# A change to a kernel

A Trainium2 kernel in raw Bass. Each change is traced through the code before it is run; then its result is given, and at the end why.

## The inputs

From the reference program:

~~~python
D_MODEL = 1024
BATCH = 1
SEQ = 512
DEPTH = 2
GRID_W = 64
CTX_LEN = 256
HEAD_DIM = 64
N_Q_HEADS = 8
N_KV_HEADS = 2
GQA_GROUP = N_Q_HEADS // N_KV_HEADS
ATTN_WIDTH = N_Q_HEADS * HEAD_DIM
KV_WIDTH = N_KV_HEADS * HEAD_DIM
CONV_GROUPS = 4
CONV_WIDTH = CONV_GROUPS * 64
CONV_K = 3
FOURIER_GROUPS = 4
FOURIER_GROUP_DIM = 64
FOURIER_WIDTH = FOURIER_GROUPS * FOURIER_GROUP_DIM
N_BRANCHES = 3
D_FF = 4 * D_MODEL
Q_BLOCK = 128
ROPE_THETA = 10000.0
ROPE_HALF = HEAD_DIM // 2
EPS = 1e-6
N_MOD = 6
OFF_B = 0
OFF_C = OFF_B + CONV_WIDTH
OFF_X = OFF_C + CONV_WIDTH
OFF_F = OFF_X + CONV_WIDTH
OFF_Q = OFF_F + FOURIER_WIDTH
OFF_K = OFF_Q + ATTN_WIDTH
OFF_V = OFF_K + KV_WIDTH
OFF_G = OFF_V + KV_WIDTH
IN_WIDTH = OFF_G + N_BRANCHES * D_MODEL
N_EVEN = (DEPTH + 1) // 2
N_ODD = DEPTH // 2
CONF_WIDTH = D_MODEL // 2
CONF_KERNEL = 31
LRU_WIDTH = D_MODEL // 2
LRU_HEADS = 8
LRU_HEAD_DIM = LRU_WIDTH // LRU_HEADS
LRU_CONV = 4
LRU_C = 8.0
AB_OUT = CONF_WIDTH + LRU_WIDTH
def setup_inputs(seed=0):
    out = dict(first_inputs(seed))
    for name, value in second_inputs(seed + 1).items():
        if name != "x":
            out[name + "_2"] = value
    return out
def setup_inputs(seed=0):
    import zlib
    import numpy as np
    out = dict(_drawn_inputs(seed))
    spreads = {}
    factors = {'ctx': 2.874,
     'g_q': 8.0,
     'g_k': 8.0,
     'conf_ln_b_2': 3.896,
     'lru_b_a_2': 22.341,
     'lru_b_x_2': 8.0}
    for name, (base, spread) in spreads.items():
        noise = np.random.default_rng([zlib.crc32(name.encode()), seed]).standard_normal(out[name].shape)
        drawn = base * np.exp(spread * noise) if base else spread * noise
        out[name] = __import__('jax').numpy.asarray(drawn.astype(out[name].dtype))
    for name, factor in factors.items():
        out[name] = (out[name] * factor).astype(out[name].dtype)
    return out
~~~

## The kernel

This version passes the check below. Parts that the changes do not touch are left out, as marked.

~~~python
from contextlib import ExitStack
import numpy as np
import concourse.bass as bass
from concourse import mybir
F32 = mybir.dt.float32
F32R = mybir.dt.float32r
ALU = mybir.AluOpType
ACT = mybir.ActivationFunctionType
AX_X = mybir.AxisListType.X
P = 128
D = 1024
KB = D // P
SEQ = 512
CTX = 256
DEPTH = 2
HEAD = 64
N_HEADS = 8
N_MOD = 6
FF = 4096
FF2 = 2816
EPS = 1e-6
R = 4
TILE = KB * P
LEAD = 3
FFN_GROUPS = ((0, 8), (8, 8), (16, 6))
FFN_TILES = sum(2 * n + KB for _, n in FFN_GROUPS)
# ... lines 27 to 33 stand in the diff
HEAD_BLOCKS = (Z_K, Z_Q, Z_Q + 1, Z_Q + 2, Z_Q + 3)
M_ORDER = (6, 7, 0, 1, 2, 3, 4, 5)
CONF_WIDTH = 31
PE_TAPS = tuple(range(1, 17))
DVE_TAPS = (0,) + tuple(range(17, CONF_WIDTH))
PAD = 16
# ... lines 40 to 43 left out
def fill_tiles(layer, stream):
    of, g0, n = HALF_GROUPS[layer, stream]
    out = []
    for i in range(16):
        out.append(("gate", i))
        for g in range(g0 + n * i // 16, g0 + n * (i + 1) // 16):
            out += [("mod", 2 * g), ("mod", 2 * g + 1)]
        if i % 4 == 3:
            out.append(("branch", i // 4))
    return out
def vector_columns():
    cols, at = {}, 0
    for name, n in (
        ("c", 8), ("c_ctx", 8), ("b_mod0", 48), ("b_mod1", 48),
# ... lines 58 to 68 left out
VCOL, N_VCOL = vector_columns()
def plan():
    steps, at = [], 0
    def add(kind, n, layer=0, stream="main"):
        nonlocal at
        steps.append((kind, layer, stream, at))
        at += n + 4 * MOD_GROUPS.get((kind, layer, stream), (0, 0, 0))[2]
    def block(layer, stream):
# ... lines 77 to 82 left out
        add("ff", 64, layer, stream)
        if layer == 0:
            add("roots", 0, 1, stream)
    add("mod", 0, 0)
    add("roots", 0, 0, "ctx")
    add("roots", 0, 0, "main")
    block(0, "ctx")
    block(0, "main")
    add("norm1", 0, 1, "ctx")
    add("z_kv", 2, 1, "ctx")
# ... lines 93 to 110 left out
def stream_tiles(w):
# ... lines 112 to 134 left out
        for kind, i in fill_tiles(layer, stream):
# ... lines 136 to 151 left out
    def ffn(gate, up, down):
        for first, n in FFN_GROUPS:
# ... lines 154 to 156 left out
            for m in range(KB):
# ... lines 158 to 160 left out
                out.append(t)
    for kind, layer, stream, at in plan()[0]:
        assert at == len(out), (kind, at, len(out))
        if (kind, layer, stream) in MOD_GROUPS:
            of, g0, n = MOD_GROUPS[kind, layer, stream]
            for g in range(g0, g0 + n):
                for kk in range(0, KB, 2):
                    part = w["w_mod"][of][kk * P:(kk + 2) * P, g * 512:(g + 1) * 512]
                    out.append(part.reshape(2, P, 512).transpose(1, 0, 2).reshape(P, TILE))
# ... lines 170 to 181 left out
        elif kind == "merge":
            cols(w["w_in"][layer], 14 * P + 2 * D, 8)
            for m in range(0, KB, 2):
                both = [w["w_attn_out"][layer][:, n * P:(n + 1) * P] for n in (m, m + 1)]
                out.append(np.concatenate(both).reshape(KB, P, P).transpose(1, 0, 2).reshape(P, TILE))
        elif kind == "w_o":
            cols(w["w_o"][layer], 0, 8)
        elif kind == "ff":
            for g in range(4):
                cols(w["w_ff1"][layer], g * D, 8)
                cols(w["w_ff2"][layer][g * D:(g + 1) * D], 0, 8)
        elif kind == "ab":
            m = w["ab_w_in_2"][0]
            cols(m, 12 * P, 4)
            for b in range(4):
                if b == 2:
                    out.append(lru_gates())
# ... lines 199 to 202 left out
            for b in range(4):
                for first in PE_TAPS[::8]:
# ... lines 205 to 207 left out
                    out.append(t.reshape(P, TILE))
# ... lines 209 to 212 left out
        elif kind == "ml_qk":
            cols(w["ml_w_in_2"][0], 0, 8)
            cols(w["ml_w_in_2"][0], D, 1)
        elif kind == "mlstm":
            for h in range(1, 8):
                cols(w["ml_w_in_2"][0], D + h * P, 1)
                cols(w["ml_w_in_2"][0], 2 * D + (h - 1) * P, 1)
            cols(w["ml_w_in_2"][0], 2 * D + 7 * P, 1)
        elif kind == "ml_gates":
            t = np.zeros((D, P), np.float32)
# ... lines 223 to 228 stand in the diff
    def put(name, v):
        at, n = VCOL[name]
        t[:, at:at + n] = np.asarray(v).reshape(n, P).T
    put("c", w["c"])
    put("c_ctx", w["c_ctx"])
    for i in range(2):
# ... lines 235 to 253 left out
    put("ml_b", np.concatenate([b[:D], b[2 * D:3 * D]]))
    gb = np.zeros(P, np.float32)
    gb[0:8], gb[32:40] = b[3 * D:3 * D + 8], b[3 * D + 8:]
# ... lines 257 to 277 left out
class Counts:
    def __init__(self):
        self.n, self.i, self.per, self.at = {}, None, {}, {}
    def now(self, sem, more=0):
        n = self.n.get(id(sem), 0) + more
        if self.i is not None and id(sem) in self.per:
            return self.i * self.per[id(sem)] + n
        assert self.i is None or n - more == self.at.get(id(sem), 0), "a count that changes in a loop"
        return n
    def next(self, sem, n=1):
        self.n[id(sem)] = self.n.get(id(sem), 0) + n
        return self.now(sem)
# ... lines 290 to 292 left out
    def leave(self, turns):
        for k, n in self.n.items():
            one = n - self.at.get(k, 0)
            assert one == self.per.get(k, 0), ("increments of one turn", one, self.per.get(k, 0))
            self.n[k] = self.at.get(k, 0) + turns * one
        self.i, self.per = None, {}
def build(nc, ws, vecs, mats, ropes, x_in, ctx_in, bv_in, out, upto=None):
    steps, n_tiles = plan()
    if upto is not None:
        n_tiles = steps[upto][3]
        steps = steps[:upto]
    with ExitStack() as stack:
        def sb(name, shape, dt=F32):
            return stack.enter_context(nc.sbuf_tensor(name, shape, dt))
        def sem(name):
            return stack.enter_context(nc.semaphore(name))
        raw = sb("raw", [P, R, TILE])
# ... lines 310 to 320 left out
        vec = sb("vec", [P, N_VCOL])
        mat = sb("mat", [P, 5 * P])
        mod = sb("mod", [P, DEPTH, N_MOD * KB, 2])
        gain = sb("gain", [P, DEPTH, 2, 2, KB])
        c_act = sb("c_act", [P, 16])
# ... lines 326 to 339 left out
        bank = [stack.enter_context(nc.psum_tensor(f"bank{i}", [P, SEQ], F32)) for i in range(4, 8)]
        ring = stack.enter_context(nc.psum_tensor("ring", [P, R, SEQ], F32))
        ones, ident, head_ones, rot = (mat[:, i * P:(i + 1) * P] for i in range(4))
# ... lines 343 to 362 left out
        loaded = [sem(f"loaded{i}") for i in range(R)]
# ... lines 364 to 369 left out
        w_ready = sem("w_ready")
        tile_done = sem("tile_done")
        post = sem("post")
        evac = sem("evac")
# ... lines 374 to 380 left out
        dve_own = sem("vector_own")
# ... lines 382 to 454 left out
        s_den = sem("denominator_ready")
        s_den_sq = sem("denominator_squared")
        s_total = sem("head_total_ready")
        s_acc = sem("squares_summed")
        s_rstd = sem("rstd_ready")
        s_rspread = sem("rstd_spread")
# ... lines 461 to 466 stand in the diff
        def length(stream):
            return SEQ if stream == "main" else CTX
        def x_of(stream):
            return x if stream == "main" else xc
        class ModGroups:
            def __init__(self, kind, layer, stream, first):
# ... lines 473 to 486 left out
        def summed_at(kind, layer, stream):
            return 0 if (kind, layer, stream) == ("roots", 0, "ctx") else 2
# ... lines 489 to 494 left out
        class Fill:
            def __init__(self, layer, stream, first, shares):
                self.first, self.T, self.layer, self.of = first, length(stream), layer, HALF_GROUPS[layer, stream][0]
# ... lines 498 to 500 left out
                def job(by):
                    n[by] += 1
                    self.reader.append((by, n[by]))
                due = None
                for t, (kind, i) in enumerate(self.tiles):
                    if kind != "mod" or i % 2 == 0:
                        self.job.append(len(self.reader))
                        for _ in range(4 if kind == "branch" else 1):
                            job("dve" if kind == "branch" else "act")
                    else:
                        self.job.append(self.job[-1])
# ... lines 512 to 515 left out
                    if kind == "mod" and i % 2:
                        due = i // 2
                assert due is None
                self.n_act, self.n_dve = n["act"], n["dve"]
                cost = {"gate": 8 * 3 * self.T, "branch": 8 * 3 * self.T, "mod": 8 * 256}
                total = sum(cost[kind] for kind, _ in self.tiles)
                self.ends, at = [0], 0
                for t, (kind, _) in enumerate(self.tiles):
                    for k in range(8):
                        at += cost[kind] / 8
                        while len(self.ends) < shares and at >= total * len(self.ends) / shares:
                            self.ends.append(8 * t + k + 1)
                self.ends.append(8 * len(self.tiles))
                assert len(self.ends) == shares + 1
            def share(self, i):
                return [divmod(s, 8) for s in range(self.ends[i], self.ends[i + 1])]
            def bank(self, job):
                return ring[:, 2 + job % 2, :self.T]
            def rows(self, half):
                return z[0:4, 15, half % 2 * 256:(half % 2 + 1) * 256]
# ... lines 536 to 543 left out
        def rows_read(fl, half):
            t = fl.tiles.index(("mod", 2 * half))
# ... lines 546 to 554 left out
        def head_root(n, w):
            return small[:, 8 * (n % 3):8 * (n % 3) + w]
        def head_rstd(n, w):
            return small[:, 24 + 8 * (n % 3):24 + 8 * (n % 3) + w]
        h_rstd = z[:, 10, :]
        def first_raw(u):
# ... lines 561 to 566 stand in the diff
            turn[0] = None
            if first + turns * size + LEAD > n_tiles:
                turns -= 1
            if turns > 1:
                with eng.Fori(0, turns, 1) as i:
                    C.enter(i, per or {})
                    turn[0] = i
                    for u in range(size):
                        body(first + u, u, i * size)
                    C.leave(turns)
                turn[0] = None
            else:
                turns = 0
            for u in range(turns * size, n):
                body(first + u, u, 0)
        def at(ap, block, off):
            if isinstance(off, int):
                return ap[:, block, :]
            return ap[:, bass.ds(off + block, 1), :].rearrange("p o n -> p (o n)")
        @block.sync
        def _(sp):
            sp.dma_start(vec[:, :], vecs).then_inc(s_vec, 16)
            sp.dma_start(raw[:, 0, :], ws[0]).then_inc(loaded[0], 16)
            sp.dma_start(mat[:, :], mats).then_inc(s_mat, 16)
            for t in range(1, R):
                sp.dma_start(raw[:, t, :], ws[t]).then_inc(loaded[t], 16)
            sp.dma_start(xc[:, :, :], ctx_in.rearrange("(k p) t -> p k t", p=P)).then_inc(s_ctx, 16)
# ... lines 594 to 608 stand in the diff
        @block.scalar
        def _(act):
            C = Counts()
            def split(c, off=0):
                t = c + LEAD
                if isinstance(off, int) and t >= n_tiles:
                    return
                act.wait_ge(loaded[t % R], off * (16 // R) + 16 * (t // R + 1))
                act.wait_ge(tile_done, off + (t + 1))
                nc.scalar.activation(w_hi[:, t % R, :], raw[:, t % R, :], ACT.Copy).then_inc(w_hi_ready, 1)
# ... lines 619 to 640 left out
            def column_roots(T, cols=root_cols):
                for tt in range(T // P):
                    nc.scalar.activation(cols[:, tt:tt + 1], bank[tt][:, 0:1], ACT.Sqrt, bias=eps[:, 0:1],
                                         scale=1.0 / D).then_inc(root_ready, 1)
# ... lines 645 to 658 left out
            def biased(c, off, o, func, column):
                nc.scalar.activation(o, ring[:, c % R, :], func, bias=column).then_inc(evac, 1)
            def col(name, i, off):
                at0 = VCOL[name][0] + i
                return vec[:, at0:at0 + 1] if isinstance(off, int) else vec[:, bass.ds(off + at0, 1)]
            def ab(first):
# ... lines 665 to 679 left out
                def lru_gates(c):
# ... lines 681 to 692 left out
                    act.sem_inc(post, 1)
# ... lines 694 to 717 left out
                def tap_tile(n):
                    split(first + n)
                    act.wait_ge(post, first + n + R)
                    act.sem_inc(post, 1)
# ... lines 722 to 767 left out
            def mix_out(layer, first):
                for u in range(KB):
# ... lines 770 to 776 left out
                    nc.scalar.activation(z[:, u, :], ring[:, c % R, :], ACT.Copy).then_inc(evac, 1)
                split(first + KB)
            def ffn(layer, first):
# ... lines 780 to 798 left out
                for m in range(2):
                    act.wait_ge(s_scaled, 2 * layer + m + 1)
                    nc.scalar.activation(scr[:, m, :], scr[:, m, :], ACT.Silu).then_inc(evac, 1)
                for u in range(4, FFN_TILES):
# ... lines 803 to 810 left out
                    nc.scalar.activation(g, g, ACT.Silu).then_inc(evac, 1)
# ... lines 812 to 823 left out
            def step(ins):
                ins.then_inc(act_own, 1)
                act.wait_ge(act_own, C.next(act_own))
# ... lines 827 to 837 left out
            def mlstm(first):
# ... lines 839 to 854 left out
                def upper_part(n):
                    act.wait_ge(s_prod, C.next(s_prod))
                    k = C.now(s_prod) - prod0 - 1
                    if k >= 2:
                        act.wait_ge(s_pv, C.now(s_pv) + k - 1)
                    j = slice(n * P, SEQ)
                    nc.scalar.activation(kv[:, 8 + 2 * (k % 2), j], scr[:, 2 + k % 2, j], ACT.Copy).then_inc(s_prod_hi, 1)
                def numerator_square(h):
                    act.wait_ge(s_pv, C.now(s_pv) + 4 * (h + 1))
# ... lines 864 to 939 left out
            def mod_rows(mg, g):
                done(mg.first + 4 * g + 3)
                if g >= 2:
                    act.wait_ge(s_mod_cols, C.now(s_mod_rows) - 1)
                nc.scalar.activation(mg.rows(g), mg.bank(g)[0:4, :], ACT.Copy).then_inc(s_mod_rows, 1)
                C.next(s_mod_rows)
            def v_tile(stream, c):
# ... lines 947 to 949 left out
                nc.scalar.activation(z[:, 13, :T], bank[2][:, :T], ACT.Copy).then_inc(evac, 1)
# ... lines 951 to 957 left out
            def head_tile(layer, stream, c, n, ss0):
# ... lines 959 to 965 left out
                nc.scalar.activation(z[:, b, :T], ring[:, c % R, :T], ACT.Copy, scale=g).then_inc(evac, 1)
# ... lines 967 to 983 left out
            def front(layer, stream, first):
                T, nf = length(stream), mix_tiles(stream)
                ss0 = C.now(ss_ready)
                def z_tile(c, block):
                    split(c)
                    done(c)
                    nc.scalar.activation(z[:, block, :T], ring[:, c % R, :T], ACT.Copy).then_inc(evac, 1)
# ... lines 991 to 1114 left out
            def merge(layer, stream, first):
                T = length(stream)
                def gate(m):
# ... lines 1118 to 1120 left out
                    nc.scalar.activation(attn_gate(m)[:, :T], ring[:, c % R, :T], ACT.Tanh, scale=0.5).then_inc(evac, 1)
# ... lines 1122 to 1134 left out
            def ff(layer, stream, first):
                T = length(stream)
                def body(c, u, off):
                    split(c, off)
                    if u % 16 >= KB:
                        return
                    done(c, off)
                    act.wait_ge(post, off + (c - 1 + R))
                    nc.scalar.activation(scr[:, u % 2, :T], ring[:, c % R, :T], ACT.Relu).then_inc(evac, 1)
                grouped(act, 64, first, body, C, size=16)
            act.wait_ge(s_vec, 16)
            act.wait_ge(consts, 1)
            nc.scalar.activation(c_act[:, :], vec[:, 0:16], ACT.Silu).then_inc(s_silu, 1)
# ... lines 1148 to 1193 left out
        def _(pe):
# ... lines 1195 to 1199 left out
            def ready(c, off=0):
                pe.wait_ge(w_ready, off + (c + 1))
# ... lines 1202 to 1240 left out
            def mod_tiles(mg, numbers):
                for i in numbers:
                    g, c = i // 4, mg.first + i
                    pe.wait_ge(w_ready, c + 1)
# ... lines 1245 to 1309 left out
            def front(stream, first):
                T, nf, main = length(stream), mix_tiles(stream), stream == "main"
# ... lines 1312 to 1364 left out
                pe.wait_ge(s_qn, C.now(s_qn))
                ready(c + 8)
                product(c + 8, T, h_hi, h_lo, o=bank[2][:, :T])
            def attention(layer, stream, first):
# ... lines 1369 to 1385 left out
                def fill(i):
                    for t, k in fl.share(i):
                        (kind, n), c, job = fl.tiles[t], first + t, fl.job[t]
                        if k == 0:
                            pe.wait_ge(w_ready, c + 1)
# ... lines 1391 to 1414 left out
                def columns(half, job):
                    bank_free(job)
                    pe.wait_ge(s_gate_read, act0 + rows_read(fl, half))
# ... lines 1418 to 1515 left out
            def reciprocals_spread(b, T):
                if b % 2 == 0:
                    pe.wait_ge(s_recip, C.next(s_recip))
                for i in range(2):
                    r = (2 * b + i) % 4 * 32
                    m = nc.tensor.matmul(bank[b][i * HEAD:(i + 1) * HEAD, :T],
                                         ident[:, r:r + 1].to_broadcast([P, HEAD]), scr[:, 2 + b // 2, :T],
                                         start=True, stop=True)
                m.then_inc(s_spread, 1)
            def merge(stream, first):
# ... lines 1526 to 1533 left out
                for j in range(4):
                    c = first + KB + j
                    ready(c)
                    for i, o in enumerate((ring[:, c % R, :T], bank[j][:, :T])):
                        for k in range(4):
                            m = three(o, *w(c, 4 * i + k), y_hi[:, 4 + k, :T], y_lo[:, 4 + k, :T], k == 0, k == 3)
                        m.then_inc(tile_done if i else s_part, 1)
            def w_o(T, first):
                k0 = C.now(lo_ready)
                C.next(lo_ready, KB)
                def body(c, u, off):
# ... lines 1545 to 1551 stand in the diff
                def body(c, u, off):
                    ready(c, off)
                    if u % 16 < KB:
                        product(c, T, h_hi, h_lo, before=blocks_ready(k0) if u % 16 == 0 else None)
                    else:
                        def hidden(k):
# ... lines 1558 to 1564 stand in the diff
                def body(c, u, off):
                    ready(c, off)
                    product(c, SEQ, a_hi, a_lo, before=blocks_ready(k0) if u == 0 and split_first else None)
                grouped(pe, n, first, body, C)
            def ab(first):
                k0 = C.now(lo_ready)
                C.next(lo_ready, KB)
                def tile(n):
                    ready(first + n)
                    product(first + n, SEQ, h_hi, h_lo, before=None if n else blocks_ready(k0))
# ... lines 1575 to 1589 left out
                for b in range(4):
                    pe.wait_ge(s_ci_lo, b + 1)
                    for n, back in enumerate(PE_TAPS):
# ... lines 1593 to 1600 left out
                def mean(b):
                    pe.wait_ge(s_conv, C.next(s_conv))
                    m = nc.tensor.matmul(bank[0][:, :], ones, z[:, 4 + b, :], start=b == 0, stop=b == 3)
# ... lines 1604 to 1621 left out
                for b in range(4):
                    pe.wait_ge(s_ln_sq, b + 1)
                    for tt in range(4):
                        m = nc.tensor.matmul(bank[1][:, 4 * b + tt:4 * b + tt + 1], scr[:, b, tt * P:(tt + 1) * P],
                                             ones[:, 0:1], start=True, stop=True)
# ... lines 1627 to 1630 left out
                for tt in range(4):
                    m = nc.tensor.matmul(bank[2][:, tt * P:(tt + 1) * P], rstd_cols[:, tt:tt + 1].to_broadcast([P, P]),
# ... lines 1633 to 1692 left out
            def mlstm(first):
# ... lines 1694 to 1702 left out
                def fill(h, steps):
                    for s in steps:
                        t, k = 2 * h + s // 8, s % 8
                        c, gate = first + t, t % 2 or h == 7
                        if k == 0:
                            pe.wait_ge(w_ready, c + 1)
# ... lines 1709 to 1797 left out
                for h in range(N_HEADS):
                    if h >= 4:
                        pe.wait_ge(lo_ready, C.now(lo_ready) + h - 3)
                    for tt in range(4):
                        m = nc.tensor.matmul(bank[h % 4][:, tt * P:(tt + 1) * P],
                                             small[:, 4 * h + tt:4 * h + tt + 1].to_broadcast([P, P]), ident,
                                             start=True, stop=True)
                    m.then_inc(s_rspread, 1)
            pe.sem_inc(tile_done, R)
# ... lines 1807 to 1809 left out
            for kind, layer, stream, first in steps:
                if kind == "mod":
                    mg = ModGroups(kind, layer, stream, first)
                    mod_tiles(mg, mg.share(0, 1))
                elif kind == "roots":
                    pe.wait_ge(root_ready, C.now(root_ready))
# ... lines 1816 to 1843 left out
                elif kind == "ffn":
                    ffn(layer, first)
                elif kind == "ml_gates":
                    plain(1, first, h_hi, h_lo)
                elif kind == "ml_qk":
                    plain(9, first, h_hi, h_lo, 0)
# ... lines 1850 to 1856 stand in the diff
            def step(ins, sem=dve_own):
                ins.then_inc(sem, 1)
                dve.wait_ge(sem, C.next(sem))
            def issue(ins, sem=dve_own):
                ins.then_inc(sem, 1)
                return C.next(sem)
            def posted():
                dve.sem_inc(post, 1)
# ... lines 1865 to 1869 left out
            def lower_w(c, off=0):
                t = c + LEAD
                if isinstance(off, int) and t >= n_tiles:
# ... lines 1873 to 1875 left out
                nc.vector.tensor_tensor(w_lo[:, u, :], raw[:, u, :], f(w_hi[:, u, :]), ALU.subtract).then_inc(w_ready, 1)
            def lower(n, src, dst, hi, bias=None, before=None):
                if before:
                    before(0)
                for k in range(n):
                    if before and k + 1 < n:
                        before(k + 1)
# ... lines 1883 to 1888 left out
            def norm(layer, stream, part):
                T, src, s = length(stream), x_of(stream), int(stream == "ctx")
                normed_parts(T, src, lambda k: gain[:, layer, part // 3, s, k:k + 1],
                             lambda k: mod[:, layer, part * KB + k, s:s + 1], None if part else first_roots(stream))
            def column_rstd(T, kept=None):
                if kept is None:
                    dve.wait_ge(root_ready, C.next(root_ready, T // P))
                else:
                    dve.wait_ge(root_ready, C.now(root_ready))
# ... lines 1898 to 1901 left out
            def normed_parts(T, src, gain_of, shift_of=None, kept=None):
                column_rstd(T, kept)
                l0 = C.now(lo_ready)
# ... lines 1905 to 1924 left out
            def squares_done():
                dve.sem_inc(s_acc, 1)
# ... lines 1927 to 1929 left out
            def mod_store(mg, tiles):
                if not mg.n:
                    return
                last = tiles >= mg.tiles
                while mg.stored < mg.n and (last or 4 * mg.stored + 5 < tiles):
                    g = mg.stored
                    dve.wait_ge(s_mod_cols, C.next(s_mod_cols))
                    b0 = VCOL[f"b_mod{mg.layer}"][0] + 4 * (mg.g0 + g)
                    o = mod[:, mg.layer, 4 * (mg.g0 + g):4 * (mg.g0 + g) + 4, :]
                    step(nc.vector.tensor_tensor(o, mg.bank(g)[:, 0:8].rearrange("p (j s) -> p j s", s=2),
                                                 vec[:, b0:b0 + 4].rearrange("p (j o) -> p j o", o=1).to_broadcast([P, 4, 2]),
                                                 ALU.add), s_mod)
                    mg.stored += 1
                if last:
                    dve.sem_inc(post, mg.tiles)
                    C.next(post, mg.tiles)
                    end = mg.g0 + mg.n
# ... lines 1947 to 1955 stand in the diff
                lower_w(c)
                dve.wait_ge(evac, C.next(evac))
                posted()
            def v_lower(stream):
                T = length(stream)
                kt = 0 if stream == "main" else SEQ // P
# ... lines 1962 to 1970 left out
            def head_normed(n, T, main):
                b = z[:, HEAD_BLOCKS[n], :T]
                if main:
                    dve.wait_ge(s_rot, C.next(s_rot))
                    issue(nc.vector.tensor_tensor(z[:, 13, :T], bank[3][:, :T], z[:, 15, :T], ALU.mult), s_rot_read)
# ... lines 1976 to 1979 left out
            def key_parts(stream):
# ... lines 1981 to 1985 left out
                for g in range(2):
                    s = slice(g * HEAD, (g + 1) * HEAD)
                    issue(nc.vector.tensor_copy(k_pair[0:HEAD, g, cols], f(y_hi[s, 0, :T])))
                    issue(nc.vector.tensor_copy(k_one[0:HEAD, g, cols], f(y_hi[s, 0, :T])))
# ... lines 1990 to 1998 left out
            def front(layer, stream, first):
                T, nf, main = length(stream), mix_tiles(stream), stream == "main"
# ... lines 2001 to 2048 left out
                dve.sem_inc(s_free, 1)
# ... lines 2050 to 2059 left out
            def queries(h, T):
                b, s = h // 2, slice(h % 2 * HEAD, (h % 2 + 1) * HEAD)
                nc.vector.tensor_copy(y_hi[s, 6 + h % 2, :T], z[s, Z_Q + b, :T]).then_inc(dve_own, 1)
                q_own[0] = C.next(dve_own)
            def query_parts(h, T):
                b, s = h // 2, slice(h % 2 * HEAD, (h % 2 + 1) * HEAD)
                other, slot = slice(HEAD - h % 2 * HEAD, P - h % 2 * HEAD), 6 + h % 2
                dve.wait_ge(dve_own, q_own[0])
# ... lines 2068 to 2071 left out
            def attention(layer, stream, first):
# ... lines 2073 to 2097 left out
                def columns(half, job):
                    dve.wait_ge(s_mod_cols, C.next(s_mod_cols))
                    b0 = VCOL[f"b_mod{fl.of}"][0] + 2 * half
# ... lines 2101 to 2167 left out
                dve.sem_inc(post, len(fl.tiles))
# ... lines 2169 to 2173 left out
            def merge(stream, first):
# ... lines 2175 to 2179 left out
                def sum_of(m, at_tile):
# ... lines 2181 to 2186 left out
                    issue(nc.vector.tensor_tensor(z[:, m, :T], z[:, m, :T], g, ALU.add), t_ready)
                def low(m):
                    dve.wait_ge(hi_ready, C.next(hi_ready))
                    issue(nc.vector.scalar_tensor_tensor(h_lo[:, m, :T], z[:, m, :T], 0.5, f(h_hi[:, m, :T]), ALU.mult,
# ... lines 2191 to 2193 left out
                lower(4, lambda k: z[:, Z_Q + k, :T], lambda k: y_lo[:, 4 + k, :T], lambda k: y_hi[:, 4 + k, :T],
                      before=normed)
                dve.sem_inc(s_free, 1)
# ... lines 2197 to 2208 left out
            def residual(c, m, off, m_off, layer, stream, part):
                T, xs, s = length(stream), x_of(stream), int(stream == "ctx")
                done(c, off)
                g = part * KB + m
                g = mod[:, layer, g, s:s + 1] if isinstance(m_off, int) else \
                    mod[:, layer, bass.ds(m_off + g, 1), s:s + 1].rearrange("p o n -> p (o n)")
# ... lines 2215 to 2217 left out
            def w_o(layer, stream, first):
                T = length(stream)
                step(nc.vector.memset(scr[:, 2, :T], 0.0))
                def body(c, u, off):
                    lower_w(c, off)
                    add_squares(residual(c, u, off, off, layer, stream, 2), T)
                grouped(dve, KB, first, body, C, {post: R, dve_own: 2 * R})
# ... lines 2225 to 2233 stand in the diff
                        step(nc.vector.tensor_copy(y_hi[:, m, :T], z[:, m % 2, :T]))
                        step(nc.vector.tensor_tensor(y_lo[:, m, :T], z[:, m % 2, :T], f(y_hi[:, m, :T]),
                                                ALU.subtract), post)
# ... lines 2237 to 2243 stand in the diff
                for k in range(KB + 1):
                    if k < KB:
                        nc.vector.scalar_tensor_tensor(z[:, k, :], z[:, k, :], gain_of(k), ring[:, 0, :],
                                                       ALU.mult, ALU.mult).then_inc(dve_own, 1)
                        C.next(dve_own)
                    if k:
                        dve.wait_ge(dve_own, C.now(dve_own) - (1 if k < KB else 0))
                        nc.vector.tensor_tensor(x[:, k - 1, :], x[:, k - 1, :], z[:, k - 1, :], ALU.add).then_inc(s_x, 1)
                        C.next(s_x)
                dve.wait_ge(s_x, C.now(s_x))
            def mix_out(layer, first):
                for u in range(KB):
                    if layer or u:
                        lower_w(first + u)
                    dve.wait_ge(evac, C.next(evac))
# ... lines 2259 to 2265 left out
            def passed(n, first):
                def body(c, u, off):
                    lower_w(c, off)
                    dve.wait_ge(evac, C.next(evac))
                    posted()
                grouped(dve, n, first, body, C, {evac: R, post: R})
            def ab(first):
                def lower_tile(n):
                    lower_w(first + n)
                def recurrent(b):
                    dve.wait_ge(post, first + b + 1 + R)
                    o = xv[:, b, :]
                    for back in range(4):
                        w_col = v("lru_w", 4 * (3 - back) + b)
                        if back == 0:
                            ins = nc.vector.tensor_scalar(o, z[:, 8 + b, :], w_col, v("lru_b", b), ALU.mult, ALU.add)
                        else:
                            ins = nc.vector.scalar_tensor_tensor(o[:, back:], z[:, 8 + b, 0:SEQ - back], w_col,
                                                                 o[:, back:], ALU.mult, ALU.add)
                        if back < 3:
                            step(ins)
                        else:
                            ins.then_inc(s_rec, 1)
# ... lines 2289 to 2301 left out
                def taps(b, start, stop):
                    o = z[:, 4 + b, :]
                    for n in range(start, stop):
                        back = DVE_TAPS[n]
                        w_col = v("conf_w", 4 * (CONF_WIDTH - 1 - back) + b)
                        if n == 0:
                            dve.wait_ge(s_ci, b + 1)
                            ins = nc.vector.tensor_scalar(o, z[:, b, :], w_col, v("conf_b", b), ALU.mult, ALU.add)
                        else:
                            dve.wait_ge(dve_own, written[b])
                            ins = nc.vector.scalar_tensor_tensor(o[:, back:], z[:, b, 0:SEQ - back], w_col, o[:, back:],
# ... lines 2313 to 2328 left out
                def scan(b):
                    dve.wait_ge(dve_own, written["d", b])
                    written["s", b] = issue(nc.vector.tensor_tensor_scan(xv[:, b, :], z[:, 8 + b, :], scr[:, b, :], 0.0,
                                                                         ALU.mult, ALU.add))
                def lru_out(b):
                    dve.wait_ge(dve_own, written["s", b])
# ... lines 2335 to 2339 left out
                def all_taps(b):
                    done(first + AB_TAPS + 2 * b + 1)
                    dve.wait_ge(dve_own, written[b])
# ... lines 2343 to 2434 left out
            def ffn(layer, first):
                column_rstd(SEQ)
                for k in range(KB + 2):
# ... lines 2438 to 2445 left out
                    if k < KB:
                        dve.wait_ge(dve_own, scaled)
# ... lines 2448 to 2468 left out
                def gated(m, up, last):
                    t = z[:, 8 + m % 2, :]
                    step(nc.vector.tensor_tensor(t, up, h_rstd, ALU.mult))
                    dve.wait_ge(evac, C.next(evac))
# ... lines 2473 to 2498 left out
            def ml_gates(first):
                lower_w(first)
                dve.wait_ge(evac, C.next(evac))
                posted()
                dve.sem_inc(s_row, 1)
# ... lines 2504 to 2513 left out
                dve.sem_inc(s_row, 1)
            def mlstm(first):
# ... lines 2516 to 2596 left out
                dve.sem_inc(post, 15)
# ... lines 2598 to 2614 left out
            dve.sem_inc(post, R)
# ... lines 2616 to 2700 left out
            dve.sem_inc(s_final, 1)
# ... lines 2702 to 2705 left out
        "ws": stream_tiles(w), "vecs": vector_table(w), "mats": mats, "ropes": ropes,
# ... lines 2707 to 2719 left out
~~~

## The check

Each version is built for the chip and then run in the instruction-level simulator with its race detector on. The run must end, and the outputs must be finite and agree with the reference within bounds. A version can fail by a data race, a semaphore race, a deadlock, NaN or inf, wrong values, a read of memory that it has not written, or a refusal by the build. The simulator fills memory that was never written with NaN and refuses most reads of bytes that still belong to an earlier tile. The race detector takes semaphore waits and drains, with what follows from them, as order. Queue order serves between TensorE's matmuls and transposes, except in the row-tile case below; on another engine it does not order a compute instruction's write after an earlier compute instruction's read, whatever the distance. It also counts as data races, when nothing orders them, two engines on one PSUM bank and 32-partition quadrant, reads included; two matmuls from different row tiles of one tiling mode into one bank and quadrant; and two Pool instructions in which different Q7 cores both read or both write the same 16 partitions, the cores being counted from each operand's start partition. A wait on an engine's compute instruction covers its earlier compute instructions. Most reads of SBUF or PSUM bytes last written under another tensor's name are refused, padding included.

## Change 1, to the kernel above

~~~diff
--- before.py
+++ after.py
@@ -27,7 +27,13 @@
 KT_ALL = (SEQ + CTX) // P
 Z_B, Z_C, Z_X, Z_F, Z_Q, Z_K = 0, 2, 4, 6, 8, 12
 MOD_GROUPS = {("mod", 0, "main"): (0, 0, 4)}
-HALF_GROUPS = {(0, "ctx"): (0, 8, 16), (0, "main"): (1, 0, 16), (1, "main"): (1, 16, 8)}
+HALF_GROUPS = {(0, "ctx"): (0, 8, 16), (0, "main"): (1, 0, 0), (1, "main"): (1, 0, 0)}
+MOD_STEPS = tuple((i, k, s) for i in range(N_MOD) for k in range(KB) for s in range(2 if i < 2 else 1))
+MOD_AT = tuple(u for u in range(60) for _ in range(2 if u % 16 == 4 else 1))
+MOD_BUFFERS = 3
+assert len(MOD_STEPS) == len(MOD_AT)
+def mod_last(i, k):
+    return max(n for n, (a, b, _) in enumerate(MOD_STEPS) if (a, b) == (i, k))
 SHIFT = 96
 FRONT = (Z_F, Z_F + 1, Z_K, Z_Q, "dft", Z_Q + 1, "mix", Z_Q + 2, Z_Q + 3,
          Z_C, Z_X, Z_B, Z_C + 1, Z_X + 1, Z_B + 1, Z_K + 1)
@@ -223,6 +229,9 @@
             t[:, 0:8] = w["ml_w_in_2"][0][:, 3 * D:3 * D + 8]
             t[:, 32:40] = w["ml_w_in_2"][0][:, 3 * D + 8:3 * D + 16]
             cols(t, 0, 1)
+    for i in range(N_MOD):
+        for k in range(KB):
+            out.append(w["w_mod"][1][k * P:(k + 1) * P, i * D:(i + 1) * D])
     return np.ascontiguousarray(np.stack(out), dtype=np.float32)
 def vector_table(w):
     t = np.zeros((P, N_VCOL), np.float32)
@@ -461,6 +470,10 @@
         s_mod_rows = sem("mod_rows_ready")
         s_mod_cols = sem("mod_columns_ready")
         s_mod = sem("mod_ready")
+        s_mod_in = [sem(f"mod_weights_loaded{i}") for i in range(MOD_BUFFERS)]
+        s_mod_read = sem("mod_weights_read")
+        s_chunk = sem("mod_products_added")
+        s_chunk_sum = sem("mod_products_summed")
         s_final = sem("result_ready")
         s_out = sem("stored")
         block = stack.enter_context(nc.Block())
@@ -561,6 +574,17 @@
             return z[:, 12 + u, :]
         def square_at(k, first, last=None):
             return scr[:, 2 if k == first else 3 if k == last else k % 2, :]
+        def mod_weights(tile):
+            b = 10 + 2 * (tile % MOD_BUFFERS)
+            return z[:, b:b + 2, :].rearrange("p a b -> p (a b)")
+        def mod_products(i, s):
+            b = 2 + 2 * (2 * (i % 2) + s)
+            return z[:, b:b + 2, :].rearrange("p a b -> p (a b)")
+        def mod_sums(i):
+            return bank[2 + i % 2][:, 0:2 * KB].rearrange("p (j s) -> p j s", s=2)
+        def summed_after(u):
+            return [i for i in range(N_MOD) if u == MOD_AT[mod_last(i, KB - 1)] + 2]
+        ff_main = next(at0 for kind, layer, stream, at0 in steps if (kind, layer, stream) == ("ff", 0, "main"))
         turn = [None]
         def grouped(eng, n, first, body, C, per=None, size=R):
             turns = n // size
@@ -594,15 +618,32 @@
             sp.dma_start(x[:, :, :], x_in.rearrange("(k p) t -> p k t", p=P)).then_inc(s_in, 16)
             for h in range(N_HEADS):
                 sp.dma_start(v_bias[:, h:h + 1], bv_in[0:1, h * P:(h + 1) * P].rearrange("o p -> p o")).then_inc(s_bv, 16)
-            groups = n_tiles // R - 1
-            with sp.Fori(0, groups, 1) as i:
-                for u in range(R):
-                    sp.wait_ge(w_ready, i * R + (u + 1))
-                    sp.dma_start(raw[:, u, :], ws[bass.ds(i * R + (R + u), 1)].rearrange("o p n -> (o p) n"))\
-                        .then_inc(loaded[u], 16)
-            for t in range((groups + 1) * R, n_tiles):
-                sp.wait_ge(w_ready, t - R + 1)
-                sp.dma_start(raw[:, t % R, :], ws[t]).then_inc(loaded[t % R], 16)
+            def load(t, at_index, after):
+                sp.wait_ge(w_ready, after)
+                sp.dma_start(raw[:, t % R, :], at_index).then_inc(loaded[t % R], 16)
+            def loads(a, b):
+                with sp.Fori(0, (b - a) // R, 1) as i:
+                    for u in range(R):
+                        sp.wait_ge(w_ready, i * R + (a + u - R + 1))
+                        sp.dma_start(raw[:, u, :], ws[bass.ds(i * R + (a + u), 1)].rearrange("o p n -> (o p) n"))\
+                            .then_inc(loaded[u], 16)
+            def mod_load(tile):
+                if tile >= MOD_BUFFERS:
+                    sp.wait_ge(s_mod_read, tile - MOD_BUFFERS + 1)
+                sp.dma_start(mod_weights(tile), ws[n_tiles + tile]).then_inc(s_mod_in[tile % MOD_BUFFERS], 16)
+            mid = -(-ff_main // R) * R
+            end = mid + 64
+            loads(R, mid)
+            for t in range(mid, end):
+                load(t, ws[t], t - R + 1)
+                for tile in range(N_MOD * KB):
+                    before = MOD_AT[mod_last(*divmod(tile - MOD_BUFFERS, KB))] if tile >= MOD_BUFFERS else -LEAD - R
+                    if t == max(mid, ff_main + before + LEAD + R):
+                        mod_load(tile)
+            last = n_tiles // R * R
+            loads(end, last)
+            for t in range(last, n_tiles):
+                load(t, ws[t], t - R + 1)
             sp.wait_ge(s_final, 1)
             sp.dma_start(out.rearrange("(k p) t -> p k t", p=P), x[:, :, :]).then_inc(s_out, 16)
             sp.wait_ge(s_out, 16)
@@ -1545,7 +1586,7 @@
                     ready(c, off)
                     product(c, T, h_hi, h_lo, before=blocks_ready(k0) if u == 0 else None)
                 grouped(pe, KB, first, body, C)
-            def ff(stream, first):
+            def ff(layer, stream, first):
                 T = length(stream)
                 k0 = C.now(lo_ready)
                 C.next(lo_ready, KB)
@@ -1558,7 +1599,20 @@
                             if u % 16 == KB and k > KB - R:
                                 pe.wait_ge(post, off + (c - KB + k + 1 + R))
                         product(c, T, y_hi, y_lo, before=hidden)
-                grouped(pe, 64, first, body, C, size=16)
+                if (layer, stream) == (0, "main"):
+                    for u in range(64):
+                        body(first + u, u, 0)
+                        for i in summed_after(u):
+                            mod_sum(i)
+                else:
+                    grouped(pe, 64, first, body, C, size=16)
+            def mod_sum(i):
+                pe.wait_ge(s_chunk, i + 1)
+                for j in range(KB):
+                    for s in range(2 if i < 2 else 1):
+                        m = nc.tensor.matmul(mod_sums(i)[:, j, s:s + 1], mod_products(i, s)[:, j * P:(j + 1) * P],
+                                             ones[:, 0:1], start=True, stop=True)
+                m.then_inc(s_chunk_sum, 1)
             def plain(n, first, a_hi, a_lo, split_first=KB):
                 k0 = C.now(lo_ready)
                 C.next(lo_ready, split_first)
@@ -1850,7 +1904,7 @@
                 elif kind == "mlstm":
                     mlstm(first)
                 elif kind == "ff":
-                    ff(stream, first)
+                    ff(layer, stream, first)
         @block.vector
         def _(dve):
             C = Counts()
@@ -1947,9 +2001,9 @@
                     for half in range(2):
                         if mg.g0 < 4 + 6 * half <= end:
                             gains(mg.layer, half)
-            def gains(layer, half):
+            def gains(layer, half, conditions=2):
                 sc, g = (3 * half + 1) * KB, VCOL[f"g{half + 1}_{layer}"][0]
-                for s in range(2):
+                for s in range(conditions):
                     step(nc.vector.scalar_tensor_tensor(gain[:, layer, half, s, :], mod[:, layer, sc:sc + KB, s],
                                                         1.0, vec[:, g:g + KB], ALU.add, ALU.mult))
             def z_tile(c):
@@ -2225,9 +2279,43 @@
                 squares_done()
             def ff(layer, stream, first):
                 T = length(stream)
-                def body(c, u, off):
+                def mod_step(u):
+                    for n in range(len(MOD_STEPS)):
+                        if MOD_AT[n] == u:
+                            i, k, s = MOD_STEPS[n]
+                            tile = i * KB + k
+                            if s == 0:
+                                dve.wait_ge(s_mod_in[tile % MOD_BUFFERS], 16 * (tile // MOD_BUFFERS + 1))
+                            o, c_col = mod_products(i, s), c_act[:, s * KB + k:s * KB + k + 1]
+                            dve.wait_ge(dve_own, C.now(dve_own))
+                            if k == 0:
+                                ins = nc.vector.tensor_scalar(o, mod_weights(tile), c_col, None, ALU.mult)
+                            else:
+                                ins = nc.vector.scalar_tensor_tensor(o, mod_weights(tile), c_col, o, ALU.mult, ALU.add)
+                            if n != mod_last(i, k):
+                                issue(ins)
+                            elif k < KB - 1:
+                                ins.then_inc(s_mod_read, 1)
+                            else:
+                                ins.then_inc(s_chunk, 1)
+                                dve.wait_ge(s_chunk, i + 1)
+                                dve.sem_inc(s_mod_read, 1)
+                    for i in range(N_MOD):
+                        if u - 1 in [a for a in range(64) if i in summed_after(a)]:
+                            mod_added(i)
+                def mod_added(i):
+                    dve.wait_ge(s_chunk_sum, i + 1)
+                    b0, n = VCOL["b_mod1"][0] + i * KB, 2 if i < 2 else 1
+                    step(nc.vector.tensor_tensor(mod[:, 1, i * KB:(i + 1) * KB, 0:n], mod_sums(i)[:, :, 0:n],
+                                                 vec[:, b0:b0 + KB].rearrange("p (j o) -> p j o", o=1)
+                                                 .to_broadcast([P, KB, n]), ALU.add))
+                    if i in (1, 4):
+                        gains(1, i // 3, n)
+                def body(c, u, off, between=None):
                     m = u % 16
                     lower_w(c, off)
+                    if between:
+                        between()
                     if m < KB:
                         dve.wait_ge(evac, C.next(evac))
                         step(nc.vector.tensor_tensor(z[:, m % 2, :T], scr[:, m % 2, :T], scr[:, m % 2, :T], ALU.mult))
@@ -2237,7 +2325,11 @@
                     else:
                         o = residual(c, m - KB, off, 0, layer, stream, 5)
                         add_squares(o, T, start=m == KB)
-                grouped(dve, 64, first, body, C, {evac: KB, dve_own: 4 * KB - 1, post: 2 * KB}, size=16)
+                if (layer, stream) == (0, "main"):
+                    for u in range(64):
+                        body(first + u, u, 0, lambda: mod_step(u))
+                else:
+                    grouped(dve, 64, first, body, C, {evac: KB, dve_own: 4 * KB - 1, post: 2 * KB}, size=16)
                 squares_done()
             def post_norm(gain_of):
                 column_rstd(SEQ)
~~~

### Trace

1. Inventory, in diff order.
- Constants: `HALF_GROUPS` for both main streams becomes empty; `MOD_STEPS`, `MOD_AT`, `MOD_BUFFERS = 3` and `mod_last` are new.
- `stream_tiles`: 48 tiles of `w_mod[1]` are appended after the ordinary stream.
- Semaphores: `s_mod_in[3]`, `s_mod_read`, `s_chunk`, `s_chunk_sum`.
- Helpers: weights in z blocks 10..15, products in z blocks 2..9, sums in `bank[2]` and `bank[3]`.
- SP: weight loads split into loop, 64 unrolled, loop, tail, with `mod_load` among the unrolled ones.
- PE: `ff` unrolled for (0, main), with `mod_sum(i)`.
- DVE: `gains` takes `conditions`; `ff` gains `mod_step` and `mod_added`, and is unrolled for (0, main).

2. Do the schedule lists match? `MOD_STEPS` has 2·8·2 + 4·8 = 64 entries. `MOD_AT` has 60 plus doubles at u = 4, 20, 36, 52, so 64. The assert holds. Doubled pairs are n = (4,5), (21,22), (38,39), (55,56). The last step, n = 63, falls at u = 59.

3. Chunk ends: n = 15, 31, 39, 47, 55, 63 give u = 14, 29, 36, 44, 52, 59. PE sums after u = 16, 31, 38, 46, 54, 61; DVE adds at u = 17, 32, 39, 47, 55, 62. All lie inside 64 tiles.

4. Layout. `w_mod[1][kP:(k+1)P, iD:(i+1)D]` is [128, 1024], and two z blocks of 512 hold it. `c_act` column `s * KB + k` matches "c" then "c_ctx". Summing partitions of `mod_products(i, s)[:, j * P:(j + 1) * P]` against `ones[:, 0:1]` yields entry m of block j, written to mod index i·8+j. The chunks with ctx values are 0 and 1, which ctx norm1 needs. `gains(1, 0, 2)` and `gains(1, 1, 1)` read chunks 1 and 4, both just stored under `step`. The values agree.

5. Can SP and DVE block each other? For tile ≥ 3, `mod_load` sits at t = ff_main + before + 7, after `load(t)`, which waits for w_ready ≥ t-3. That lowering is done at u = before, just ahead of `mod_step(before)`. The following wait for `s_mod_read` ≥ tile-2 is met by that same `mod_step`, whose own weights were loaded earlier. Example: tile 3, before = MOD_AT[1] = 1, t = ff_main+8. Last: tile 47, before = MOD_AT[60] = 56, t = ff_main+63, below mid+64. DVE at u needs raw tile u+3 and its mod weights, while SP holds at events of u = t-7. No cycle is found.

6. Ordinary loads: `loads(R, mid)` starts with a = 4, u = 0, waiting for 4+0-4+1 = 1, as the old code did. mid and end are multiples of 4, so `raw[:, u, :]` is the right slot. Each mod buffer has its own DMA semaphore and one load in flight, with threshold 16·(tile//3+1). This closes on `s_mod_in[tile % MOD_BUFFERS]`.

7. Product reuse. Chunk 2 writes z 2..3 from n = 32 (u = 30). Chunk 0's PE reads ended before `wait_ge(s_chunk_sum, 1)` at u = 17. Chunk 3 starts at u = 37 against an add at 32, chunk 4 at 45 against 39, chunk 5 at 52 against 47. All are ordered. The ff body itself uses z 0 and 1 in the printed lines.

8. PSUM. `mod_sum(2)` rewrites bank 2 after `s_chunk` ≥ 3, which DVE raises long after its stepped read for chunk 0. Adjacent sums use different banks. Each column is a lone start=True matmul, so clearing the bank's bits spoils nothing. The later roots step follows `squares_done()`, after the u = 62 read. No collision appears.

9. Initial loads into z 10..15 at t = mid wait for w_ready ≥ mid-3, which is reached inside w_o, past DVE's merge work. Part of the norm and merge uses of z is left out, so the final reader of those blocks cannot be confirmed.

10. Is each DVE accumulation ordered after the previous write of `o`? The code waits `dve.wait_ge(dve_own, C.now(dve_own))` before each step. A step with n == `mod_last(i, k)` and k < 7 signals only `ins.then_inc(s_mod_read, 1)`, which is not `dve_own`. Normally a body lies between: for m < 8 it has two `dve_own` steps, and for m ≥ 8 the per-turn count 4·KB-1 = 31 leaves 15 for eight tiles (an increment or two each). A wait on one of those later instructions covers the accumulate. So at one step per u the order holds.

11. Doubled slots have no body between. (4,5): i = 0, k = 2, s = 0 then 1, different `o`, and the first is issued on `dve_own`. (21,22): i = 1, k = 2 s = 1, then k = 3 s = 0. The first writes z 8..9, the second updates z 6..7, whose last write n = 20 was issued at u = 19. (55,56): chunk 4's end waits on `s_chunk`, and chunk 5 starts other blocks. These three are clean.

12. (38,39) at u = 36: i = 2, s = 0, k = 6 then k = 7. Both use `mod_products(2, 0)` = z 2..3. Step 38 writes it and increments only `s_mod_read`. Step 39 runs `scalar_tensor_tensor(o, ..., o, ...)`, reading and rewriting the same bytes. Its waits are `s_mod_in[2]` for tile 23 and `dve_own` at a count unchanged since before step 38.

13. Does tile 23's DMA imply step 38 finished? `mod_load(23)` waits for `s_mod_read` ≥ 21, which is tile 20's read. Step 38 reads tile 22, whose increment takes the count to 23. So it does not. The Trainium skill's Vector engine page says the DRAIN does not make a same-engine read-after-write safe and that a semaphore is needed. Step 39 therefore reads z 2..3 with nothing ordering it after step 38's write.

14. Weighing. Sequencing, layout, banks and DMA slots close on printed lines; the hidden uses of z stay unresolved. The pair n = 38, 39 is an unordered write and read/write of one buffer on VectorE, present on every schedule. The race detector is expected to report it, ahead of any value comparison.

Verdict before the run: it fails with a data race (chance of passing: 5 in 100).

### Result

The version failed with a data race.

~~~text
RaceCondition: Single-core race (core 0)
READ(z) without proper synchronization with prior op WRITE(z) which is DVE instruction #1192, but this READ is only synchronized with DVE instructions through #1190.
Prior Instruction I-21730 : DVE TensorScalarPtr wait:S[vector_own]>=422 out=[dt.float32@z_set+1024:[[8192, 128], [1, 1024]]] in=[dt.float32@z_set+6144:[[8192, 128], [1, 1024]], dt.float32@c_act_set+6:[[16, 128], [1, 1]], dt.float32@z_set+1024:[[8192, 128], [1, 1024]]] op0=AluOpType.mult reverse0=False op1=AluOpType.add reverse1=False apply_transpose=False is_tensor_scalar_addr=False is_scalar_tensor_tensor=True is_tensor_tensor_scan=False negate_second_output=False  update:S[mod_weights_read]++1
Current Instruction I-21733 : DVE TensorScalarPtr wait:S[vector_own]>=422 out=[dt.float32@z_set+1024:[[8192, 128], [1, 1024]]] in=[dt.float32@z_set+7168:[[8192, 128], [1, 1024]], dt.float32@c_act_set+7:[[16, 128], [1, 1]], dt.float32@z_set+1024:[[8192, 128], [1, 1024]]] op0=AluOpType.mult reverse0=False op1=AluOpType.add reverse1=False apply_transpose=False is_tensor_scalar_addr=False is_scalar_tensor_tensor=True is_tensor_tensor_scan=False negate_second_output=False  update:S[mod_products_added]++1
~~~

## Trying a fix

Step 12 found this: prior I-21730 is n = 38 and current I-21733 is n = 39, both on z at 1024. Both wait for `vector_own` 422; the first raises only `mod_weights_read`. The repair tried here waits for that count, `tile`, before accumulating.

~~~diff
--- before.py
+++ after.py
@@ -2288,4 +2288,5 @@
                                 dve.wait_ge(s_mod_in[tile % MOD_BUFFERS], 16 * (tile // MOD_BUFFERS + 1))
                             o, c_col = mod_products(i, s), c_act[:, s * KB + k:s * KB + k + 1]
+                            dve.wait_ge(s_mod_read, tile)
                             dve.wait_ge(dve_own, C.now(dve_own))
                             if k == 0:
~~~

Each tile raises `s_mod_read` once, at its last step or after the chunk's wait, so before tile 23 the count reaches 23 exactly when n = 38 has written. The wait needs only earlier VectorE work, so it cannot deadlock, and it covers every other step too. Chunks 0 and 1 already used all the product blocks without a report. What remains is later: the end of chunk 2 with its sum, chunks 3 to 5, and left-out readers of `mod` or z in layer 1. Chance of passing: 77 in 100.

The patched version passed the check.

The patched version passed the check, though it was not run on a chip, so the missing order was the whole failure that the simulator could see. The patch cures the fault and keeps the change's schedule and buffers. At n = 22 it also waits for n = 21, which writes other blocks, an order that the fault did not need. A body between the two steps would also order them, as step 10 argues for the other steps; that was not run.

## Why change 1 failed

The check takes semaphore waits and drains as order on VectorE, and a wait on a compute instruction's increment covers that instruction and the earlier compute instructions of that engine. The `dve_own` count for which n = 39 waits was reached before n = 38, and n = 38 raises only `s_mod_read`, so that wait does not cover it. Before the change these product steps did not exist, and the three VectorE instructions printed in the `m < KB` branch of the `ff` body go through `step`, which waits for its own increment. The Trainium skill's measured stale reads are `[P,1]` operands and a tile's tail, so harm on a chip in this 1024-column pass is unclear.

The trace in hindsight. The forecast of a data race was right, and its cause is the one reported. Step 12 decided it, with step 13 ruling out order through tile 23's load. Step 9 left the last readers of z 10..15 open, and steps 4, 7, 8 and 10 lean partly on left-out bodies. The patched version keeps those buffers, that schedule and the 64-tile load window and passes, which settles the doubts of steps 4, 7, 8 and 9 for the simulator alone. It does not test step 10 by itself, because the added wait now also orders those product steps; for that step there is only the failing run, which reported no race before u = 36. The trace named no second fault, and none showed.

To carry over. When a chain of dependent instructions on one engine, TensorE aside, signals different semaphores on different branches, check that each step waits, directly or through another engine that waited, for its predecessor's increment, for that of a compute instruction issued after the predecessor on the same engine, or for a drain, especially where the schedule puts two steps with no other instruction between them.
